# A change to a kernel

A Trainium2 kernel in raw Bass. Each change is traced through the code before it is run; then its result is given, and at the end why.

## The inputs

From the reference program:

~~~python
D_MODEL = 1024
BATCH = 1
SEQ = 256
DEPTH = 1
HG_HEADS = 4
HG_DK = 128
HG_DV = 128
HG_KEY_WIDTH = HG_HEADS * HG_DK
HG_WIDTH = HG_HEADS * HG_DV
HG_CHUNK = 64
MB_HEADS = 8
MB_DH = 64
MB_WIDTH = MB_HEADS * MB_DH
MB_BLOCK = 256
MB_TOPK = 3
MB_QCHUNK = 16
REL_BUCKETS = 32
REL_MAX_DIST = 128
N_GROUPS = 4
EXPERTS_PER_GROUP = 8
N_EXPERTS = N_GROUPS * EXPERTS_PER_GROUP
TOP_K = 2
EXPERT_HIDDEN = 512
MOE_BLOCK = 128
DN_ALPHA = (2.0 * DEPTH) ** 0.25
DN_BETA = (8.0 * DEPTH) ** -0.25
NORM_EPS = 1e-5
IN_SIZES = (HG_KEY_WIDTH, HG_KEY_WIDTH, HG_WIDTH, HG_WIDTH, MB_WIDTH, MB_WIDTH, MB_WIDTH, D_MODEL, D_MODEL)
IN_COLS = sum(IN_SIZES)
DEPTH_2 = 2
N_MIXERS = 4
N_META = 16
Q_BLOCK = 128
EPS = 1e-6
POOL_WINDOWS = (2, 4, 8, 16)
N_POOL_GROUPS = len(POOL_WINDOWS)
POOL_GROUP = D_MODEL // N_POOL_GROUPS
N_HEADS = 16
HEAD_DIM = D_MODEL // N_HEADS
MLA_HEADS = 16
MLA_Q_RANK = 384
MLA_KV_RANK = 256
MLA_NOPE = 64
MLA_ROPE = 32
MLA_V = 64
ROPE_THETA = 10000.0
def setup_inputs(seed=0):
    out = dict(first_inputs(seed))
    for name, value in second_inputs(seed + 1).items():
        if name != "x":
            out[name + "_2"] = value
    return out
def setup_inputs(seed=0):
    import zlib
    import numpy as np
    out = dict(_drawn_inputs(seed))
    spreads = {}
    factors = {'b_in': 3.787,
     'lb_logits': 5.752,
     'hg_norm_g': 3.24,
     'rel_bias': 3.893,
     'b_group': 4.096,
     'b_expert': 7.213,
     'ln2_b': 13.742,
     'norm_mix_2': 3.107,
     'norm_ffn_2': 3.443,
     'pool_scale_2': 3.699,
     'final_norm_2': 8.03}
    for name, (base, spread) in spreads.items():
        noise = np.random.default_rng([zlib.crc32(name.encode()), seed]).standard_normal(out[name].shape)
        drawn = base * np.exp(spread * noise) if base else spread * noise
        out[name] = __import__('jax').numpy.asarray(drawn.astype(out[name].dtype))
    for name, factor in factors.items():
        out[name] = (out[name] * factor).astype(out[name].dtype)
    return out
~~~

## The kernel

This version passes the check below. Parts that the changes do not touch are left out, as marked.

~~~python
import math
import numpy as np
import concourse.bass as bass
from concourse import mybir
F32 = mybir.dt.float32
F32R = mybir.dt.float32r
U32 = mybir.dt.uint32
I32 = mybir.dt.int32
ALU = mybir.AluOpType
ACT = mybir.ActivationFunctionType
AX = mybir.AxisListType.X
D = 1024
S = 256
NMETA = 16
L = S + NMETA
DFF = 2816
ALPHA = 2.0 ** 0.25
KEEP = 32
GR = 4 * KEEP
NE = 32
OVR = S - KEEP
# ... lines 22 to 43 left out
def shape_constants():
# ... lines 45 to 61 left out
    put("slot", 2 * KEEP * np.arange(16)[None, :] + KEEP * (p[:, None] >= 64) + p[:, None] % KEEP)
# ... lines 63 to 86 left out
class Sems:
    def __init__(self, nc, names):
        self.by = {n: nc.alloc_semaphore(n) for n in names.split()}
    def __getattr__(self, name):
        return self.by[name]
class Bag:
    pass
class Chain:
    def __init__(self, sem):
        self.sem, self.n = sem, 0
    def __call__(self, instr):
        instr.then_inc(self.sem, 1)
        self.n += 1
        return self.n
# ... lines 101 to 107 stand in the diff
        return w[rows[0]:rows[1], c0:c0 + n].rearrange("(c p) n -> p c n", p=128)
    win = t["w_in"]
    for nm in ("f", "q", "i", "mq", "mk", "mv", "g"):
        c0 = {"q": 0, "f": 512, "i": 1024, "g": 1536, "mq": 2048, "mk": 2560, "mv": 3072}[nm]
        w, c = (512, 4) if nm in ("i", "mv") else (256, 8)
        for j in range(2):
            units.append((nm, j, win[c0 // 256 + j].rearrange("p (c n) -> p c n", c=c), w, c))
    for nm, c0 in (("ga", 3584), ("gb", 4608)):
        for j in range(4):
            units.append((nm, j, win[c0 // 256 + j].rearrange("p (c n) -> p c n", c=8), 256, 8))
    for nm in ("w_proj_a", "w_proj_b"):
        for j in range(2):
            units.append((nm, j, tcols(t[nm], (0, 512), 512 * j, 512), 512, 4))
# ... lines 121 to 127 stand in the diff
    def dn(e):
        for j in range(2):
            units.append(("dn", (e, j), pair(t["w_down"][e], j), 1024, 2))
    for e in range(NE):
        gu(e)
        if e:
            dn(e - 1)
    dn(NE - 1)
    def ffn_units(i):
        for f in range(11):
            units.append(("fg", (i, f), tcols(t["ffn_w_gate"][i], (0, D), 256 * f, 256), 256, 8))
            units.append(("fu", (i, f), tcols(t["ffn_w_up"][i], (0, D), 256 * f, 256), 256, 8))
# ... lines 140 to 157 left out
def memory(nc, t):
    K = Bag()
    K.t = t
    base = (nc.sbuf_base + 63) // 64 * 64
    KB = 1024
    A0 = 105 * KB
    def sb(name, cols, at, dt=F32, rows=128):
        return nc.alloc_sbuf_tensor_at(name, [rows, cols], dt, offset=base + at)
    def view(x, off, dims, p0=0, rows=128):
        a = x[:, :]
        w = a.ap[0][0]
        return bass.AP(tensor=a.tensor, offset=p0 * w + off, ap=[[w, rows]] + [list(v) for v in dims])
    PS = nc.alloc_psum_tensor("PS", [128, 4096], F32)
    def bank(b, off, *dims, p0=0, rows=128):
        return view(PS, 512 * b + off, dims, p0, rows)
    K.sb, K.view, K.bank = sb, view, bank
    K.raw = [sb(f"raw{i}", 2048, 8 * KB * i) for i in range(RN)]
    K.hi = [sb(f"hi{i}", 2048, 48 * KB + 8 * KB * i, F32R) for i in range(HN)]
    K.lo = [sb(f"lo{i}", 2048, 72 * KB + 8 * KB * i, F32R) for i in range(HN)]
    K.cm = sb("cm", CMW, 96 * KB)
    K.pc = sb("pc", PCW, 96 * KB + 7936)
    K.small = sb("small", 128, 96 * KB + 7936 + 512)
    K.flag = sb("flag", 8, 96 * KB + 7936 + 1024, U32)
    def con(name, off=0, w=None, p0=0, rows=128):
        o, cw = CM[name]
        return view(K.cm, o + off, [[1, w or cw]], p0, rows)
    def par(name, i=0, w=1):
        return view(K.pc, PC[name][0] + i, [[1, w]])
    K.con, K.par = con, par
    K.sm = lambda o, w=1: view(K.small, o, [[1, w]])
# ... lines 188 to 193 left out
    K.XH, K.XL = area("XH", 2048, F32R), area("XL", 2048, F32R)
    K.QT, K.BT, K.KT, K.VA, K.GT = (area(n, 1024) for n in ("QT", "BT", "KT", "VA", "GT"))
    K.MQ, K.MK, K.MV = (area(n, 1024) for n in ("MQ", "MK", "MV"))
    K.SGA, K.SGB = area("SGA", 2048), area("SGB", 2048)
    K.DE = [area("D0", 1024), area("D1", 1024)]
    at -= 4096
    K.SL = area("SL", 1024)
    K.QE, K.KE = area("QE", 1024), area("KE", 1024)
    K.AA0, K.AA1 = area("AA0", 1024), area("AA1", 512)
    K.TT = [area(f"TT{i}", 512) for i in range(2)]
    K.PT = area("PT", 768)
    at = A0 + 97 * KB + 512
    K.BIA = area("BIA", 1024)
    K.rowp = area("rowp", NL, rows=1)
    assert at <= 207 * KB, at
    K.SCN = sb("SCN", 1024, A0 + 4 * (2048 * 2 + 1024 * 8 + 4096 + 1024))
    K.xraw = sb("xraw", 2048, A0 + 4 * (2048 * 2 + 1024 * 8))
    K.hot = sb("hot", 384, A0 + 4 * (2048 * 3 + 1024 * 8), rows=33)
    K.rbs = sb("rbs", 8, A0 + 4 * (2048 * 3 + 1024 * 8) + 1536, rows=33)
    K.wtab = sb("wtab", 384, A0 + 4 * (2048 * 3 + 1024 * 8) + 1600, rows=8)
    K.d_tab = nc.dram_tensor("d_tab", (8, 384), F32).ap()
    K.d_o = nc.dram_tensor("d_o", (NE * OVR, D), F32).ap()
    K.OT = sb("OT", 1024, A0 + 4 * (2048 * 2 + 1024 * 8 + 4096))
    K.OAH = sb("OAH", 1024, A0 + 4 * (2048 * 2), F32R)
    K.OAL = sb("OAL", 1024, A0 + 4 * (2048 * 2 + 1024), F32R)
    K.OBH = sb("OBH", 1024, A0 + 4 * (2048 * 2 + 2048), F32R)
    K.OBL = sb("OBL", 1024, A0 + 4 * (2048 * 2 + 3072), F32R)
    K.xtok = sb("xtok", 2048, A0 + 4 * (2048 * 3 + 1024 * 8 + 2048 + 2048))
    K.MXH = sb("MXH", 2048, A0, F32R)
    K.MXL = sb("MXL", 2048, A0 + 8192, F32R)
    K.LG = sb("LG", 1024, A0 + 92 * KB)
    K.LBT = sb("LBT", 1024, A0 + 88 * KB)
    K.WR = sb("WR", 8 * NL, A0 + 96 * KB)
    K.WRG = sb("WRG", 16 * NL, A0 + 28 * KB + 512)
    K.S12 = sb("S12", 2 * NL, A0 + 31 * KB + 640)
    K.X1 = sb("X1", 2048, A0 + 56 * KB)
    K.RTR = sb("RTR", 1024, A0 + 24 * KB)
    K.ST = sb("ST", 64, A0 + 28 * KB)
    K.X1T = sb("X1T", 2048, A0 + 48 * KB)
    K.UI = sb("UI", 64, A0 + 28 * KB + 256, U32)
    K.rt = lambda o, *d: view(K.RTR, o, list(d))
    K.XS = [sb(f"XS{i}", 8 * GR, A0 + (48 + 4 * i) * KB) for i in range(2)]
    K.SS = [sb(f"SS{i}", 2 * GR, A0 + (96 + i) * KB) for i in range(2)]
    K.WS = [sb(f"WS{i}", GR, A0 + 98 * KB + 512 * i) for i in range(2)]
    K.DSTB = sb("DSTB", 512, A0 + 99 * KB)
    K.T1 = sb("T1", 256, A0 + 101 * KB, rows=64)
    K.HT = [sb("HT", 128, A0 + 30 * KB + 512)] * (NE - 1) + [sb("HTL", 128, A0 + 31 * KB + 64)]
    masks = 96 * KB + 4 * CM["masks"][0]
    K.Y = sb("Y", 1024, masks, F32R)
    K.DIA = sb("DIA", 512, masks)
    K.SEL = sb("SEL", 256, A0 + 24 * KB + 2880, F32R)
    K.SF = sb("SF", 2 * GR, A0 + 28 * KB + 512)
    K.SW = sb("SW", 2 * GR, A0 + 29 * KB + 512)
    K.DG = sb("DG", 8, A0 + 31 * KB)
    K.AI = sb("AI", 128, A0 + 31 * KB + 64)
    K.PM = sb("PM", POOLW, A0 + 40 * KB + 512)
    K.LROW = sb("LROW", 2048, A0 + 64 * KB, rows=1)
    K.LGB = sb("LGB", 2048, A0 + 16 * KB)
    K.MT = sb("MT", 1024, A0 + 80 * KB, rows=NMETA)
    K.GUW = sb("GUW", 8192, A0 + 64 * KB)
    K.DNW = sb("DNW", 4096, A0 + 32 * KB)
    K.XG = sb("XG", 8 * OVR, A0 + 16 * KB)
    K.OVS = sb("OVS", 2 * OVR, A0)
    K.OVT = sb("OVT", 512, A0 + 2 * KB)
    K.OVG = sb("OVG", 512, A0 + 4 * KB)
    K.OVY = sb("OVY", 512, A0 + 6 * KB)
    K.OVX = sb("OVX", OVR, A0 + 8 * KB)
    K.RO = [sb(f"RO{n}", 1024, A0 + 64 * KB + 4 * KB * n) for n in range(4)]
    K.RZ = sb("RZ", 1024, A0 + 80 * KB)
    K.SCR = sb("SCR", 1024, A0 + 72 * KB)
    K.PW = sb("PW", 2048, A0)
    K.UR = sb("UR", 2048, A0 + 48 * KB)
    K.MW = sb("MW", 16 * NMETA, A0 + 84 * KB)
    K.MU = sb("MU", 256, A0 + 85 * KB)
    K.PMM = sb("PMM", 8 * NMETA, A0 + 45 * KB, rows=NMETA)
    K.MTT = sb("MTT", 8 * NMETA, A0 + 46 * KB)
    K.MM = sb("MM", 16 * NMETA, A0 + 46 * KB + 512)
    K.HH = sb("HH", 8 * L, A0 + 32 * KB)
    K.AH = sb("AH", 8 * L + 128, A0, F32R)
    K.AL = sb("AL", 8 * L + 128, A0 + 9 * KB, F32R)
    K.RS = sb("RS", L, A0 + 18 * KB)
    K.SQ1 = sb("SQ1", L, A0 + 18 * KB + 1088)
    K.SQS = sb("SQS", L, A0 + 18 * KB + 2176)
    K.AM = sb("AM", 128 + AW, A0 + 22 * KB)
    K.AMR = sb("AMR", 128 + AW, A0 + 22 * KB, F32R)
    K.FH = sb("FH", 22 * L, A0 + 41 * KB, F32R)
    K.FL = sb("FL", 22 * L, A0 + 41 * KB + 88 * L, F32R)
    K.XF = sb("XF", 8 * L, A0 + 41 * KB + 88 * L + 56 * L)
    K.F2 = [sb(f"F2{i}", 4 * L, A0 + 41 * KB + 2 * 88 * L + 16 * L * i) for i in range(2)]
    assert 41 * KB + 2 * 88 * L + 32 * L <= 102 * KB
    K.Q2 = sb("Q2", 8 * S, A0 + 41 * KB)
    K.K2 = sb("K2", 8 * 384, A0 + 49 * KB)
    K.V2 = sb("V2", 3072, A0 + 61 * KB)
    K.VP = sb("VP", 256, masks)
    K.SELV = sb("SELV", NMETA, masks + 1024)
    K.LA = sb("LA", 8 * 32, masks + 2048)
    K.EE = [sb(f"EE{i}", 2 * AW, A0 + 73 * KB + 8 * AW * i) for i in range(2)]
    K.PP = [sb(f"PP{i}", 2 * AW, A0 + 73 * KB + 8 * AW * (2 + i)) for i in range(2)]
    K.PL = [sb(f"PL{i}", 2 * AW, A0 + 73 * KB + 8 * AW * (2 + i), F32R) for i in range(2)]
    K.PH = [sb(f"PH{i}", 2 * AW, A0 + 25 * KB + 256 + 8 * AW * i, F32R) for i in range(2)]
    K.LAT = sb("LAT", 256, A0 + 24 * KB + 256, F32R)
    K.OH2 = sb("OH2", 8 * S, A0 + 86 * KB, F32R)
    K.OL2 = sb("OL2", 8 * S, A0 + 94 * KB, F32R)
    K.GN = sb("GN", 1024, A0 + 97 * KB)
    K.SCQ = sb("SCQ", 2048, A0)
    K.OUTB = sb("OUTB", 2048, A0 + 22 * KB)
    K.hc = lambda x, k, n=1: view(x, L * k, [[1, n * L]])
    K.tc = lambda x, k, q0=0: view(x, L * k + q0, [[1, L - q0]])
    K.pm = lambda off, w, rows=128: view(K.PM, off, [[1, w]], rows=rows)
    K.two = lambda x: view(x, 0, [[AW, 2], [1, AW]])
    K.units = weight_units(t)
    K.NU = len(K.units)
    K.at = {(u[0], u[1]): i for i, u in enumerate(K.units)}
    K.E0, K.P0 = K.at["gu", (0, 0)], K.at["pw", 0]
    E0, P0 = K.E0, K.P0
    spare = [sb(f"spare{i}", 2048, A0 + off * KB) for i, off in enumerate((40, 80, 64, 32, 16, 0, 8, 72, 88))]
    halves = [sb(f"half{i}", 2048, 48 * KB + 8 * KB * off) for i, off in enumerate((0, 3, 1, 4, 2, 5))]
# ... lines 311 to 326 stand in the diff
            x, name = K.raw[(i - P0 - 1) % RN], f"raw{(i - P0 - 1) % RN}"
        count[name] = count.get(name, 0) + 1
        K.rbuf[i], K.filled[i], K.slot_before[i] = x, (name, 16 * count[name]), last.get(name)
        last[name] = i
    K.lent_left = E0 + LENT
    K.last_half = ("early6", 16 * (count["early6"] + 1))
    K.direct = [0, 1, *range(E0, P0 + 1), P0 + 2]
    K.kept = [K.at["qkv", (2, j)] for j in range(4)]
    K.split = [i for i in range(K.NU) if i not in K.direct]
    K.hi_at = {i: n + 1 for n, i in enumerate(K.split)}
    K.lo_at = K.hi_at
    K.pj = {0: ("a0", 2), 1: ("a0", 4)}
# ... lines 339 to 349 left out
def bank_left(e, K, S, u):
# ... lines 351 to 353 left out
    elif who == "a":
# ... lines 355 to 357 left out
def stationary(pe, K, i, o, m, ks, xh, xl, start=True, stop=True, before=None, c0=0):
    h, l, n = K.hi[i % HN], K.lo[i % HN], K.units[i][3]
    w = lambda x, c: K.view(x, n * c + 128 * m, [[1, 128]])
    for c, k in enumerate(ks, c0):
# ... lines 362 to 364 left out
        pe.matmul(o, w(h, c), xl(k), start=False, stop=False)
        r = pe.matmul(o, w(l, c), xh(k), start=False, stop=stop and c == c0 + len(ks) - 1)
    return r
def moving(pe, K, i, o, ks, xh, xl, start=True, stop=True, c0=0):
    h, l, n = K.hi[i % HN], K.lo[i % HN], K.units[i][3]
    for c, k in enumerate(ks, c0):
        pe.matmul(o, xh(k), K.view(h, n * c, [[1, n]]), start=start and c == c0, stop=False)
        pe.matmul(o, xl(k), K.view(h, n * c, [[1, n]]), start=False, stop=False)
        r = pe.matmul(o, xh(k), K.view(l, n * c, [[1, n]]), start=False, stop=stop and k == ks[-1])
    return r
def pe_mixers(pe, K, S):
    view, bank, con = K.view, K.bank, K.con
# ... lines 377 to 386 stand in the diff
                              start=k == 0 and m == 0, stop=k == 7, skip_group_check=True)
        r.then_inc(S.unit, 1)
        loaded(pe, K, S, 1)
        for k in range(8):
            for m in range(2):
                r = pe.matmul(bank(1, 256 * m, [1, 256]), view(K.rbuf[1], 256 * k + 128 * m, [[1, 128]]), view(K.xraw, 256 * k, [[1, 256]]),
                              start=k == 0 and m == 0, stop=k == 7, skip_group_check=True)
        r.then_inc(S.unit, 1)
    def project_t(u, mid=None):
        lo_done(pe, K, S, u)
        if u == 2:
            pe.wait_ge(S.xl, 2)
# ... lines 399 to 442 left out
    first()
# ... lines 444 to 470 left out
    def moba_scores(g):
# ... lines 472 to 475 left out
        for a in range(2):
            p0 = 64 * a
            mq = lambda i: view(K.MQ, 256 * g + 128 * i, [[1, 128]], p0, 64)
            pe.matmul(bank(3 + a, 0, [1, 128]), mq(0), view(K.MK, 256 * g, [[1, 128]], p0, 64), start=True, stop=True)
            r = pe.matmul(bank(3 + a, 128, [1, 256]), mq(1), view(K.MK, 256 * g, [[1, 256]], p0, 64), start=True, stop=True)
# ... lines 481 to 492 left out
    def moba_pv(g):
# ... lines 494 to 500 left out
        for a in range(2):
            h = 2 * g + a
            pe.matmul(bank(7, 0, [1, 256], p0=64 * a, rows=64), view(K.MV, 64 * h, [[1, 64]]), view(K.PT, 384 * a, [[1, 256]]), start=True, stop=False)
            r = pe.matmul(bank(7, 128, [1, 128], p0=64 * a, rows=64), view(K.MV, 512 + 64 * h, [[1, 64]]), view(K.PT, 384 * a + 256, [[1, 128]]),
# ... lines 505 to 512 left out
    for w in range(2):
        src = ((K.OAH, K.OAL), (K.OBH, K.OBL))[w]
        for j in range(2):
# ... lines 516 to 521 left out
            elif w == 0:
# ... lines 523 to 526 left out
            for m in range(4):
                r = stationary(pe, K, i, bank(b + m // 2, 256 * (m % 2), [1, 256]), m, range(4),
                               lambda k: view(src[0], 256 * k, [[1, 256]]), lambda k: view(src[1], 256 * k, [[1, 256]]))
# ... lines 530 to 532 left out
    def out_tile(j, i, c0=0, c1=4):
# ... lines 534 to 545 left out
        elif j == 3 and i == 0:
# ... lines 547 to 567 left out
def turn_rows(pe, K, S, n, i, k0, k1):
    pe.wait_ge(S.x1_r, n + 1)
    for k in range(k0, k1):
        r = pe.transpose(K.bank(2 * i, 128 * k, [1, 128]), K.view(K.X1, 1024 * i + 128 * k, [[1, 128]]), K.con("ident"))
# ... lines 572 to 600 left out
GB, DB, PB = 4, 6, 7
def down_bank(e):
    return DB if e < NE - 1 else GB + e % 2 - 1
# ... lines 604 to 609 left out
def pe_experts(pe, K, S, e0, e1):
    view, bank, con = K.view, K.bank, K.con
    def gather(g, n):
# ... lines 613 to 617 left out
            else:
                pe.wait_ge(S.warm, 2)
            if n < 4:
                pe.wait_ge(S.x1_dve, 2 if n < 2 else 3)
        else:
            pe.wait_ge(S.sel, g)
            pe.wait_ge(S.xs, gathered(g, n))
        if n == (4 if g == 0 else 2):
            pe.wait_ge(S.sw, g + 1)
            for i in range(2):
                r = pe.matmul(bank(b, 0, [1, GR]), con("ones"), view(K.SW, GR * i, [[1, GR]]), start=i == 0, stop=i == 1)
        else:
# ... lines 630 to 636 stand in the diff
        pe.wait_ge(S.hm, e + 1)
        for c in range(2):
            r = pe.transpose(bank(GB + e % 2, 64 * c, [1, 64]), view(K.T1, c, [[2, 128]], rows=64), con("ident", w=64, rows=64))
        r.then_inc(S.tr, 1)
# ... lines 641 to 646 stand in the diff
        for j in range(4):
            if e == 1 and j == 2:
                turn(0)
            if e == NE - 1 and j == 2:
                first_means()
            i = K.at["gu", (e, j)]
            loaded(pe, K, S, i)
            if j == 0 and e >= 2:
                pe.wait_ge(S.ht, e - 1)
            elif j == 0:
                if e:
                    pe.wait_ge(S.xs, 5)
                else:
                    pe.wait_ge(S.dve_step, STEP["count"])
# ... lines 661 to 667 stand in the diff
    def down(e):
        for j in range(2):
            i = K.at["dn", (e, j)]
            if i == K.P0 - 1:
                pe.wait_ge(S.by[K.last_half[0]], K.last_half[1])
            else:
                loaded(pe, K, S, i)
            if j == 0:
                pe.wait_ge(S.ht, e + 1)
                if 0 < e < NE - 1:
                    pe.wait_ge(S.y_lo, 4 * e)
                elif e == 0:
                    pe.wait_ge(S.xs, 5)
# ... lines 681 to 687 stand in the diff
        pe.wait_ge(S.pick, q + 1)
        for i in range(2):
            for c in range(2):
                r = pe.matmul(bank(2 * i + c, 0, [1, 512]), view(K.SEL, 128 * i, [[1, 128]]), view(K.Y, 512 * c, [[1, 512]]),
                              start=False, stop=False, skip_group_check=True)
            r.then_inc(S.comb, 1)
    def last_combine():
        pe.wait_ge(S.pick, 16)
        for c in range(2):
            pe.wait_ge(S.y_lo, 4 * NE - 2 + 2 * c)
            for i in range(2):
                pe.matmul(bank(2 * i + c, 0, [1, 512]), view(K.SEL, 128 * i, [[1, 128]]), view(K.Y, 512 * c, [[1, 512]]),
# ... lines 700 to 708 left out
    def first_units():
# ... lines 710 to 712 left out
        for c in range(2):
            for g in range(4):
                r = pe.matmul(bank(PB, 0, [1, 256], p0=32 * g, rows=32), view(K.MW, 2 * NMETA * (2 * g + c), [[1, 2 * NMETA]]),
                              view(K.PW, 256 * (2 * g + c), [[1, 256]]), start=c == 0, stop=c == 1)
        r.then_inc(S.um_pe, 1)
    def fill(n):
        for _ in range(n):
            pe.matmul(bank(GB + 1, 0, [1, 256]), con("ident"), view(K.cm, 0, [[1, 256]]), start=True, stop=True)
# ... lines 721 to 723 left out
    for e in range(e0, e1):
# ... lines 725 to 732 left out
        if e == 2:
            pe.wait_ge(S.act_step, STEP["rows"])
            for i in range(2):
                for c in range(2):
                    pe.matmul(bank(2 * i + c, 0, [1, 512]), K.AI[:, :], view(K.X1, 1024 * i + 512 * c, [[1, 512]]), start=True, stop=False,
# ... lines 738 to 756 left out
        elif e == NE - 1:
# ... lines 758 to 769 left out
def pe_columns(pe, K, S, ni, b, tiles):
    sq_done(pe, S, ni)
    for n, (p0, w) in enumerate(tiles):
        r = pe.matmul(K.bank(b, n, [1, 1], rows=w), K.view(K.SQS, p0, [[1, w]]), K.con("ones", w=1), start=True, stop=True)
# ... lines 774 to 776 left out
def pe_second(pe, K, S):
    view, bank, con, tc, pm = K.view, K.bank, K.con, K.tc, K.pm
    def turn(i, h):
# ... lines 780 to 785 left out
        for k in range(4 * h, 4 * h + 4):
            r = pe.transpose(bank(4, 128 * k, [1, 128]), view(K.X1, 1024 * i + 128 * k, [[1, 128]]), con("ident"))
# ... lines 788 to 839 left out
def pe_ffn(pe, K, S, i, q0):
# ... lines 841 to 847 left out
    def bank_free(f, b):
# ... lines 849 to 853 left out
        elif i == 0:
            if b < 2:
                pe.wait_ge(S.ur, 4)
            elif b in (4, 5):
# ... lines 858 to 860 left out
        elif b < 4:
# ... lines 862 to 871 left out
    for f in range(11):
        b = lambda which, m: 2 * (f % 2) + 4 * which + m
        units = [K.at[nm, (i, f)] for nm in ("fg", "fu")]
        if f == 0 and i == 0:
            lo_done(pe, K, S, units[0])
            loaded(pe, K, S, units[1])
            for k in range(8):
# ... lines 879 to 886 left out
                for m in range(2):
                    if k == 0:
                        bank_free(f, b(1, m))
                    r = pe.matmul(bank(b(1, m), 0, [1, w]), view(K.rbuf[units[1]], 256 * k + 128 * m, [[1, 128]]), tc(K.XF, k),
# ... lines 891 to 893 left out
            continue
        for which, n in enumerate(units):
            lo_done(pe, K, S, n)
            if f == 0 and which == 0:
# ... lines 898 to 904 left out
                continue
# ... lines 906 to 916 left out
    for c in range(4):
        b0 = 2 * (c % 2)
        for k3 in range(3):
# ... lines 920 to 922 left out
            for m in range(2):
                if k3 == 0 and c < 2:
                    pe.wait_ge(S.f_gate, 11 * i + 11 - c)
                elif k3 == 0:
                    pe.wait_ge(S.hu, 8 * (2 * i + 1) + 2 * (c - 2) + m + 1)
                r = stationary(pe, K, n, bank(b0 + m, 0, [1, w]), m, ks, lambda k: view(K.FH, w * k, [[1, w]]),
                               lambda k: view(K.FL, w * k, [[1, w]]), start=k3 == 0, stop=k3 == 2,
                               before=hidden if c == 0 and m == 0 else None)
                if k3 == 2 and m == 0:
                    r.then_inc(S.fd, 1)
            r.then_inc(S.unit, 1)
def last_bank(i, h):
    return (2, 3, 6, 7)[2 * i + h]
def pe_last_down(pe, K, S):
    view, bank = K.view, K.bank
    units = [K.at["fd", (1, t)] for t in range(11)]
    def chunk(t, c, i, halves):
        n, k = units[t], 2 * t + c
# ... lines 941 to 947 stand in the diff
    def ready(t):
        lo_done(pe, K, S, units[t])
        pe.wait_ge(S.f_lo, 11 + t + 1)
    pe.wait_ge(S.f_gate, 21)
    pe.wait_ge(S.f_up, 21)
    pe.wait_ge(S.hu, 24)
    for i in range(2):
        for k in range(8):
            pe.matmul(bank(last_bank(i, k // 4), 128 * (k % 4), [1, 128]), view(K.HH, L * k + NMETA + 128 * i, [[1, 128]]), K.con("ident"),
                      is_transpose=True, start=k % 4 == 0, stop=False, skip_group_check=True)
    for t in range(9):
        ready(t)
# ... lines 960 to 983 left out
def chunk_left(e, S, i, j, m):
# ... lines 985 to 987 left out
    elif t - 2 >= 21:
        e.wait_ge(S.wo_out, t - 2 - 21 + 1)
    else:
# ... lines 991 to 993 left out
        elif c == 6:
# ... lines 995 to 997 left out
def pe_attention(pe, K, S):
# ... lines 999 to 1002 left out
    def qkv(i, j):
        n = K.at["qkv", (i, j)]
        lo_done(pe, K, S, n)
        if i < 2:
            q0, w = (NMETA, S_) if i == 0 else (0, L)
            for m in range(2):
                if j:
                    chunk_left(pe, S, i, j, m)
                elif i == 0:
# ... lines 1012 to 1024 left out
        for v in range(3):
            if j:
                chunk_left(pe, S, i, j, v)
            elif v == 0:
                pe.wait_ge(S.pool_step, STEP["pads"])
            elif v == 2:
# ... lines 1031 to 1035 left out
    def last_values(n, b):
        pe.wait_ge(S.dve_step, STEP["last"])
        for c in range(2):
            for g in range(4):
                k = 2 * g + c
                r = pe.matmul(bank(b, 0, [1, 256], p0=32 * g, rows=32), view(K.LA, 32 * k, [[1, 32]]), view(K.rbuf[n], 256 * k, [[1, 256]]),
# ... lines 1042 to 1076 left out
    def out(g):
# ... lines 1078 to 1085 left out
        for n, (k0, q0, wd, c) in enumerate(ATILES):
            for w in range(2):
                r = pe.matmul(bank(bo, q0, [1, wd], p0=64 * w, rows=64), view(K.V2, 1024 * n + 64 * (2 * g + w), [[1, 64]]),
# ... lines 1089 to 1092 left out
    def wo(j):
# ... lines 1094 to 1096 left out
        for m in range(2 if j < 4 else 8):
# ... lines 1098 to 1100 left out
            elif m < 2:
                pe.wait_ge(S.wo_out, 7 + m)
            elif m < 4:
# ... lines 1104 to 1135 left out
def loaded(e, K, S, i):
    name, n = K.filled[i]
    e.wait_ge(S.by[name], n)
def left(e, K, S, i):
    if K.P0 < i <= K.P0 + HN:
        e.wait_ge(S.unit, K.P0)
    elif i >= HN:
        e.wait_ge(S.unit, i - HN + 1)
def round_hi(act, K, S, i):
    n = K.units[i][3] * K.units[i][4]
    loaded(act, K, S, i)
    left(act, K, S, i)
    act.copy(K.view(K.hi[i % HN], 0, [[1, n]]), K.view(K.rbuf[i], 0, [[1, n]])).then_inc(S.hi, 1)
def round_part(act, K, S, i, n, of):
    w = 2048 // of
    part = lambda x: K.view(x, w * n, [[1, w]])
    loaded(act, K, S, i)
    left(act, K, S, i)
    r = act.copy(part(K.hi[i % HN]), part(K.rbuf[i]))
    if n == of - 1:
        r.then_inc(S.hi, 1)
def act_mixers(act, K, S):
# ... lines 1158 to 1165 stand in the diff
    def gates_f(u):
        act.wait_ge(S.unit, u + 1)
        if u == 0:
            act.wait_ge(S.pc, 16)
            act.wait_ge(S.lb, 3)
        for m in range(2):
            h = 2 * u + m
            act.activation(view(K.BT, 256 * h, [[1, 256]]), bank(u, 256 * m, [1, 256]), ACT.Sigmoid, bias=par("b_in", 4 + h))
            act.activation(view(K.KT, 256 * h, [[1, 256]]), bank(u, 256 * m, [1, 256]), ACT.Sigmoid, bias=sm(32 + h), scale=-1.0).then_inc(S.f_sig, 1)
    def evacuate(u, x, bcol, func):
        act.wait_ge(S.unit, u + 1)
        j = K.units[u][1]
# ... lines 1178 to 1180 left out
    def level(n):
# ... lines 1182 to 1187 left out
        elif n == 1:
# ... lines 1189 to 1194 left out
    def project(u):
        if u + 2 < K.E0:
# ... lines 1197 to 1200 left out
        elif nm == "mq":
            evacuate(u, K.MQ, 16, ACT.Identity)
        elif nm == "mk":
            evacuate(u, K.MK, 20, ACT.Identity)
        elif nm == "g":
            evacuate(u, K.GT, 12, ACT.Silu)
        elif nm == "ga":
            evacuate(u, K.SGA, 28, ACT.Sigmoid)
        elif nm == "gb":
# ... lines 1210 to 1264 left out
    row = lambda src: bass.AP(tensor=src.tensor, offset=src.offset, ap=[[0, 128], [1, 1024]])
# ... lines 1266 to 1300 left out
def act_experts(act, K, S, e0, e1):
    view, bank = K.view, K.bank
    def gather(g, n):
        act.wait_ge(S.gat, gathered(g, n) + 1)
        b = gather_bank(g, n)
        if n == (4 if g == 0 else 2):
            if g >= 2:
                act.wait_ge(S.ht, 4 * (g - 1))
            o, w = K.WS[g % 2][:, :], GR
        else:
            if g >= 2 and n == 0:
                act.wait_ge(S.unit, K.at["gu", (4 * (g - 2) + 3, 3)] + 1)
            w = (2 if g == 0 else 4) * GR
            o = view(K.XS[g % 2], w * n, [[1, w]])
        act.copy(o, bank(b, 0, [1, w])).then_inc(S.xs, 1)
    def gate(e):
        act.wait_ge(S.unit, K.at["gu", (e, 3)] + 1)
        if e:
            act.wait_ge(S.tr, e)
        act.activation(K.T1[:, :], bank(GB + e % 2, 0, [1, 256], rows=64), ACT.Silu).then_inc(S.silu, 1)
    def store(e):
# ... lines 1322 to 1324 left out
        for c in range(4):
            act.copy(view(K.Y, 256 * c, [[1, 256]], 64 * (e % 2), KEEP), bank(down_bank(e), 0, [1, 256], p0=32 * c, rows=KEEP)).then_inc(S.y_hi, 1)
# ... lines 1327 to 1336 left out
    for e in range(max(e0, 1), e1):
# ... lines 1338 to 1353 left out
        elif e == NE - 2:
            act.activation(K.MT[:, :], K.MT[:, :], ACT.Copy, scale=view(K.small, 83, [[1, 1]], rows=NMETA)).then_inc(S.um, 1)
        elif e == NE - 1:
# ... lines 1357 to 1360 left out
def late_tile(K, n):
    t = K.t
    x, off, rows, w, src = ((K.LROW, 0, 1, 1024, t["ln2_g"]), (K.LROW, 1024, 1, 1024, t["ln2_b"]), (K.MT, 0, NMETA, D, t["meta"]),
                            (K.MTT, 0, 128, 8 * NMETA, t["metaT"]), (K.PMM, 0, NMETA, 8 * NMETA, t["poolm"]))[n]
    if len(src.shape) == 1:
        src = src.rearrange("(o n) -> o n", o=1)
    return K.view(x, off, [[1, w]], rows=rows), src
def act_late(act, K, S, n):
    dst, src = late_tile(K, n)
    act.dma_start(dst, src).then_inc((S.ln2, S.ln2, S.mt, S.hm_t, S.hm_t)[n], 16)
# ... lines 1371 to 1373 left out
def act_half_squares(act, K, S, i, h):
    act.activation(K.view(K.SCR, 512 * h, [[1, 512]]), K.view(K.X1, 1024 * i + 512 * h, [[1, 512]]), ACT.Square, scale=1.0 / 32,
# ... lines 1376 to 1387 left out
def act_second(act, K, S, out):
    view, bank, par, hc = K.view, K.bank, K.par, K.hc
    rows = lambda i: view(K.X1, 1024 * i, [[1, 1024]])
# ... lines 1391 to 1393 left out
    def units(i, n):
        if i and n:
            act.wait_ge(S.unit, K.P0 + 1)
# ... lines 1397 to 1399 left out
    loaded(act, K, S, K.P0)
# ... lines 1401 to 1404 left out
    for n in range(2):
        round_part(act, K, S, K.P0 + 1, n, 4)
# ... lines 1407 to 1411 left out
    round_part(act, K, S, K.P0 + 1, 2, 4)
# ... lines 1413 to 1416 left out
    round_part(act, K, S, K.P0 + 1, 3, 4)
# ... lines 1418 to 1484 left out
def act_attention(act, K, S):
# ... lines 1486 to 1489 left out
    def values(j):
        for v in range(3):
            x = bank(chunk_bank(2, j, v), 0, [1, 256])
            if v == 2:
# ... lines 1494 to 1497 left out
                continue
# ... lines 1499 to 1534 left out
    for v, (p0, w) in enumerate(((0, 128), (128, 128), (256, 16))):
# ... lines 1536 to 1565 left out
def rest_lo(e, K, S, i):
    n = K.units[i][3] * K.units[i][4]
    loaded(e, K, S, i)
    e.wait_ge(S.hi, K.hi_at[i])
    left(e, K, S, i)
    r = e.tensor_tensor(K.view(K.lo[i % HN], 0, [[1, n]]), K.view(K.rbuf[i], 0, [[1, n]]),
                        K.view(K.hi[i % HN], 0, [[1, n]]).bitcast(F32), ALU.subtract)
    r.then_inc(S.lo, 1)
def dve_ahead(dve, K, S, i, end):
    if i + 2 < end:
        rest_lo(dve, K, S, i + 2)
def dve_mixers(dve, K, S, own):
    view, bank, sm, par, con = K.view, K.bank, K.sm, K.par, K.con
    half = lambda x, n: view(x, 1024 * n, [[1, 1024]])
# ... lines 1580 to 1587 stand in the diff
    dve.tensor_tensor(sm(0, 4), par("lb", 0, 4), par("lb", 4, 4), ALU.max).then_inc(S.lb, 1)
    dve.wait_ge(S.lb, 1)
    dve.tensor_tensor(sm(4, 4), par("lb", 0, 4), sm(0, 4), ALU.subtract)
    dve.tensor_tensor(sm(8, 4), par("lb", 4, 4), sm(0, 4), ALU.subtract).then_inc(S.lb, 1)
    dve.tensor_scalar(sm(32, 4), par("b_in", 4, 4), -1.0, None, ALU.mult).then_inc(S.lb, 1)
    dve.wait_ge(S.act_step, STEP["lb_exp"])
    dve.tensor_tensor(sm(20, 4), sm(12, 4), sm(16, 4), ALU.add).then_inc(S.lb, 1)
    dve.wait_ge(S.lb, 4)
    dve.reciprocal(sm(20, 4), sm(20, 4)).then_inc(S.lb, 1)
    dve.wait_ge(S.lb, 5)
    dve.tensor_tensor(sm(LB, 4), sm(12, 4), sm(20, 4), ALU.mult)
    dve.tensor_tensor(sm(OLB, 4), sm(16, 4), sm(20, 4), ALU.mult).then_inc(S.lb, 1)
    def gates_f(u):
# ... lines 1601 to 1608 left out
    def project(u):
        dve_ahead(dve, K, S, u, K.E0)
# ... lines 1611 to 1690 left out
    def moba_softmax(g):
# ... lines 1692 to 1707 left out
        dve_ahead(dve, K, S, 17 + g, K.E0)
# ... lines 1709 to 1717 left out
    for g in range(4):
        if g == 3:
            dve_ahead(dve, K, S, 21, K.E0)
# ... lines 1721 to 1753 left out
def dve_row_norm(dve, K, S, own, i, n, src, g, b, between=None):
    o = K.view(K.X1, 1024 * i, [[1, 1024]])
    st = lambda c, w: K.view(K.ST, 32 * i + c, [[1, w]])
    for c in range(2):
        r = dve.bn_stats(st(6 * c, 6), src(512 * c, 512))
# ... lines 1759 to 1767 left out
    a = own(dve.scalar_tensor_tensor(o, src(0, 1024), st(12, 1), g, ALU.subtract, ALU.mult))
# ... lines 1769 to 1775 left out
def group_rows(e, K, S, own, g):
    view, rt = K.view, K.rt
    iota = K.con("iota", w=GR)
    s, f = ([view(x, GR * i, [[1, GR]]) for i in range(2)] for x in (K.SS[g % 2], K.SF))
    d = (lambda i, c: rt(DST + 2 * i + c, [1, 1])) if g == 0 else (lambda i, c: view(K.DG, 2 * i + c, [[1, 1]]))
    if g:
        a = own(e.tensor_scalar(view(K.DG, 0, [[1, 4]]), rt(DST, [1, 4]), float(-GR * g), None, ALU.add))
# ... lines 1783 to 1790 left out
def group_weights(e, K, S, own, g):
    view, rt = K.view, K.rt
    iota = K.con("iota", w=GR)
    f, w = ([view(x, GR * i, [[1, GR]]) for i in range(2)] for x in (K.SF, K.SW))
# ... lines 1795 to 1802 left out
def dve_router(dve, K, S, own):
    view, bank, rt, UI = K.view, K.bank, K.rt, K.UI
    st = lambda i, c, w=1: view(K.ST, 32 * i + c, [[1, w]])
    rows = lambda i, c, w: view(K.X1, 1024 * i + c, [[1, w]])
# ... lines 1807 to 1890 left out
    dve.tensor_scalar(rt(OV, [1, 4]), rt(RA, [1, 4]), float(KEEP), None, ALU.is_ge)
    a = own(dve.scalar_tensor_tensor(rt(DP, [1, 4]), rt(EF, [1, 4]), float(KEEP), rt(RA, [1, 4]), ALU.mult, ALU.add))
# ... lines 1893 to 1908 left out
    group_weights(dve, K, S, own, 0).then_inc(S.sw, 1)
# ... lines 1910 to 1912 left out
    dve.tensor_scalar(rt(OVM, [1, 4]), rt(RA, [1, 4]), float(KEEP), None, ALU.is_lt)
    a = own(dve.scalar_tensor_tensor(rt(OD, [1, 4]), rt(EF, [1, 4]), float(OVR), rt(RA, [1, 4]), ALU.mult, ALU.add))
    own.wait(dve, a)
    a = own(dve.scalar_tensor_tensor(rt(OD, [1, 4]), rt(OD, [1, 4]), float(-KEEP), rt(OV, [1, 4]), ALU.add, ALU.mult))
# ... lines 1917 to 1922 left out
    a = own(dve.tensor_scalar(rt(MAXC, [1, 1]), rt(MAXC, [1, 1]), float(KEEP), None, ALU.is_gt))
    own.wait(dve, a)
    dve.tensor_copy(view(K.flag, 0, [[1, 1]]), rt(MAXC, [1, 1])).then_inc(S.dve_step, 1)
def dve_experts(dve, K, S, own, e0, e1):
    view, bank = K.view, K.bank
    def gate(e):
        dve.wait_ge(S.silu, e + 1)
        dve.tensor_tensor(K.T1[:, :], K.T1[:, :], bank(GB + e % 2, 0, [1, 256], p0=64, rows=64), ALU.mult).then_inc(S.hm, 1)
    def store(e):
        if e >= 2:
            dve.wait_ge(S.comb, 2 * (e // 2))
        for c in range(4):
            dve.wait_ge(S.y_hi, 4 * e + c + 1)
            h, l = (view(K.Y, 256 * c, [[1, 256]], 64 * (e % 2) + KEEP * n, KEEP) for n in range(2))
            dve.tensor_tensor(l, bank(down_bank(e), 0, [1, 256], p0=32 * c, rows=KEEP), h.bitcast(F32), ALU.subtract).then_inc(S.y_lo, 1)
    def turn(e):
# ... lines 1939 to 1943 left out
        dve.tensor_tensor(view(K.HT[e], 0, [[KEEP, 4], [1, KEEP]]), bank(GB + e % 2, 0, [KEEP, 4], [1, KEEP]),
                          view(K.WS[g % 2], KEEP * (e % 4), [[0, 4], [1, KEEP]]), ALU.mult).then_inc(S.ht, 1)
# ... lines 1946 to 1959 left out
    for e in range(e0, e1):
# ... lines 1961 to 1972 left out
        if e % 4 == 0 and g + 1 < 8:
            dve.wait_ge(S.gat, gathered(g + 1))
            r, _ = group_rows(dve, K, S, own, g + 1)
            r.then_inc(S.sel, 1)
            group_weights(dve, K, S, own, g + 1).then_inc(S.sw, 1)
# ... lines 1978 to 1995 left out
def dve_second(dve, K, S, own):
# ... lines 1997 to 2000 left out
    def norm(i, between=None):
# ... lines 2002 to 2011 left out
        for c in range(2):
            o, gain, offset = (view(x, n + 512 * c, [[1, 512]]) for x, n in ((K.X1, 1024 * i), (K.LGB, 0), (K.LGB, 1024)))
# ... lines 2014 to 2022 left out
    rest_lo(dve, K, S, K.P0 + 1)
# ... lines 2024 to 2113 left out
def dve_attention(dve, K, S, own):
# ... lines 2115 to 2161 left out
    for v, w in enumerate((128, 128, 16)):
# ... lines 2163 to 2168 left out
    last = lambda x: view(x, 256, [[L, 8], [1, 32]]).bitcast(F32)
    dve.tensor_tensor(view(K.LA, 0, [[32, 8], [1, 32]]), last(K.AH), last(K.AL), ALU.add).then_inc(S.dve_step, 1)
# ... lines 2171 to 2262 left out
def pool_second(pool, K, S, own):
    loaded(pool, K, S, K.P0)
# ... lines 2265 to 2267 left out
    pool.wait_ge(S.unit, K.P0 + 1)
# ... lines 2269 to 2271 left out
    for ni in range(3):
        for k in range(8):
            pool_chunk(pool, K, S, own, ni, k, 0 if ni < 2 else NMETA)
        if ni == 1:
            pool.wait_ge(S.unit, K.at["qkv", (0, 0)])
            pool.memset(K.view(K.V2, 2048, [[1, 1024]]), 0.0).then_inc(S.pool_step, 1)
def sp_load(sp, K, S, i):
    n = K.slot_before[i]
    if n in K.direct or n in K.kept:
        sp.wait_ge(S.unit, n + 1)
    elif n is not None:
        lo_done(sp, K, S, n)
# ... lines 2284 to 2295 stand in the diff
        sp_load(sp, K, S, i)
    sp.wait_ge(S.mo_lo, 4)
    sp.wait_ge(S.mo_pv, 4)
    for i in range(7):
        sp_load(sp, K, S, K.E0 + i)
    sp.wait_ge(S.unit, 24)
    for i in range(7, 11):
        sp_load(sp, K, S, K.E0 + i)
    for i in range(11, 17):
        sp.wait_ge(S.unit, 28 + (i - 11) // 2)
        sp_load(sp, K, S, K.E0 + i)
    sp.wait_ge(S.unit, 30)
    for i in range(17, 19):
        sp_load(sp, K, S, K.E0 + i)
    sp.wait_ge(S.x1_r, 3)
# ... lines 2311 to 2323 stand in the diff
        sp.dma_start(K.view(K.rbuf[i], D * c, [[1, D]]), K.units[i][2][:, c, :]).then_inc(S.by[name], 16)
    sp_load(sp, K, S, K.P0)
    sp_load(sp, K, S, K.P0 + 1)
    sp.dma_start(K.PM[:, :], K.t["pool"]).then_inc(S.pm, 16)
    for i in range(K.P0 + 2, K.P0 + 1 + RN):
        sp_load(sp, K, S, i)
def sp_second(sp, K, S, out):
    for i in range(K.P0 + 1 + RN, K.NU):
        if i == K.at["fu", (1, 5)]:
            sp.wait_ge(S.unit, K.at["wo", 4] + 1)
            sp.dma_start(K.GN[:, :], bass.AP(tensor=K.t["fn"].tensor, offset=0, ap=[[0, 128], [1, 1024]])).then_inc(S.gn, 16)
        sp_load(sp, K, S, i)
    for n, (i, h) in enumerate(((0, 0), (0, 1), (1, 1))):
# ... lines 2337 to 2348 left out
def over_pe(pe, K, S):
    view, bank, con = K.view, K.bank, K.con
    pe.wait_ge(S.ov_sel, 1)
    for k in range(8):
        if k:
            pe.wait_ge(S.ov_x, k)
        for i in range(2):
            r = pe.matmul(bank(4, 0, [1, OVR]), view(K.X1, 1024 * i + 128 * k, [[1, 128]]), view(K.OVS, OVR * i, [[1, OVR]]), start=i == 0, stop=i == 1)
# ... lines 2357 to 2359 left out
    for n, (s0, w) in enumerate(OV_ROWS):
# ... lines 2361 to 2379 left out
def over_act(act, K, S):
# ... lines 2381 to 2384 left out
    for n, (s0, w) in enumerate(OV_ROWS):
        act.wait_ge(S.ov_mm, 9 + 4 * n)
        act.activation(view(K.OVG, 0, [[1, 512]], rows=w), bank(5, 0, [1, 512], rows=w), ACT.Silu).then_inc(S.ov_x, 1)
def over_dve(dve, K, S):
# ... lines 2389 to 2402 left out
    for n, (s0, w) in enumerate(OV_ROWS):
# ... lines 2404 to 2413 left out
def over_sp(sp, K, S, e):
    t, view = K.t, K.view
    sp.dma_start(view(K.GUW, 0, [[1024, 8], [1, 1024]]), t["w_gate_up"][bass.ds(e, 1)].rearrange("o (c p) n -> p (o c) n", p=128)).then_inc(S.ov_w, 16)
    sp.dma_start(view(K.DNW, 0, [[1024, 4], [1, 1024]]), t["w_down"][bass.ds(e, 1)].rearrange("o (c p) n -> p (o c) n", p=128)).then_inc(S.ov_w, 16)
    for n, (s0, w) in enumerate(OV_ROWS):
# ... lines 2419 to 2456 left out
for _names in ("tab_mm s12_mm wo_half rank_mm count_mm rows_mm", "lb_exp f_log g_exp e_exp rows amr",
               "blank scan tab_out s12 g_dif hot2 e_dif dst sel0 count diag row near pad sel_v last", "zero wrg pads v_zero"):
    STEP.update({n: i + 1 for i, n in enumerate(_names.split())})
NAMES = """
unit hi lo warm pe_step act_step dve_step pool_step dve_own pool_own act_own early0 early1 early2 early3 early4 early5 early6 early7 early8 half0 half1 half2 half3 half4 half5
raw0 raw1 raw2 raw3 raw4 raw5 pc scn rows hot cm tab tt0 tt1 xt ln1 wr pm ln2 mt hm_t am outs
# ... lines 2463 to 2465 left out
sel sw gat xs silu hm tr ht y_hi y_lo pick comb lg2 lgb ov_sel ov_own ov_mm ov_x ov_dve ov_w ov_y ov_g ov_end
# ... lines 2467 to 2494 left out
def layout(inputs):
# ... lines 2496 to 2504 left out
    a = {
        "x": x,
        "xT": x[0].T.reshape(8, 128, S).transpose(1, 0, 2).reshape(128, 2048),
# ... lines 2508 to 2516 left out
        "w_gate_up": g["w_gate_up"][0], "w_down": g["w_down"][0],
# ... lines 2518 to 2533 left out
~~~

## The check

Each version is built for the chip and then run in the instruction-level simulator with its race detector on. The run must end, and the outputs must be finite and agree with the reference within bounds. A version can fail by a data race, a semaphore race, a deadlock, NaN or inf, wrong values, a read of memory that it has not written, or a refusal by the build. The simulator fills memory that was never written with NaN and refuses most reads of bytes that still belong to an earlier tile.

## Change 1, to the kernel above

~~~diff
--- before.py
+++ after.py
@@ -101,7 +101,8 @@
     def wait(self, e, n):
         e.wait_ge(self.sem, n)
 RN, HN = 6, 3
-LENT = 7 * 21
+TWICE = 2 * 21
+LENT = TWICE + 5 * 20
 def weight_units(t):
     units = []
     def tcols(w, rows, c0, n):
@@ -121,7 +122,7 @@
     for j in range(4):
         units.append(("w_out", j, tcols(t["w_out"], (512 * (j // 2), 512 * (j // 2) + 512), 512 * (j % 2), 512), 512, 4))
     def pair(w, j):
-        return w[256 * j:256 * j + 256, :].rearrange("(p c) n -> p c n", c=2)
+        return w[512 * (j // 2):512 * (j // 2) + 512, :].rearrange("(p c) n -> p c n", c=4)[:, 2 * (j % 2):2 * (j % 2) + 2, :]
     def gu(e):
         for j in range(4):
             units.append(("gu", (e, j), pair(t["w_gate_up"][e], j), 1024, 2))
@@ -311,16 +312,38 @@
     early = [(x, f"early{i}") for i, x in enumerate(spare)]
     own = [(K.raw[i], f"raw{i}") for i in range(RN)] + [(halves[i], f"half{i}") for i in range(6)]
     ring = early[:4] + own[:3] + early[4:5] + own[3:] + early[5:]
+    twos = [("early3", "early0"), ("raw0", "raw1"), ("raw2", "raw3"), ("raw4", "raw5"), ("half0", "half2"), ("half4", "half1"), ("half3", "half5"),
+            ("early6", "early4"), ("early2", "early7"), ("early1", "early8")]
+    at_base = (A0 + 32 * KB, 0, 16 * KB, 32 * KB, 48 * KB, 64 * KB, 80 * KB, A0 + 8 * KB, A0 + 64 * KB, A0 + 80 * KB)
+    wide = [sb(f"wide{i}", 4096, a) for i, a in enumerate(at_base)]
+    K.fours = {}
+    def fours(i):
+        name, (e, j), *_ = K.units[i]
+        w = (t["w_gate_up"] if name == "gu" else t["w_down"])[e]
+        return w[256 * j:256 * j + 512, :].rearrange("(p c) n -> p (c n)", c=4)
     K.rbuf, K.filled, K.slot_before = {}, {}, {}
-    count = {f"early{i}": 1 for i in range(8)}
+    K.first = dict.fromkeys(range(E0, P0), 0)
+    count = {f"early{i}": 1 for i in (0, 1, 4, 5)}
     last = {"raw0": 0}
     for i in range(1, K.NU):
         if i < E0:
             x, name = K.raw[i % RN], f"raw{i % RN}"
-        elif i < E0 + LENT:
+        elif i < E0 + TWICE:
             x, name = ring[(i - E0) % len(ring)]
+        elif i < P0 - 2:
+            n = (i - E0 - TWICE) // 2
+            n = n % 10 if i < E0 + LENT else 1 + (n - (LENT - TWICE) // 2) % 6
+            lower, upper = twos[n]
+            if (i - E0) % 2 == 0:
+                count[lower] = count.get(lower, 0) + 1
+                K.fours[i] = fours(i)
+                K.slot_before[i] = max(last[lower], last[upper])
+                for k, name in enumerate((lower, upper)):
+                    K.rbuf[i + k], K.first[i + k], K.filled[i + k] = wide[n], 2048 * k, (lower, 16 * count[lower])
+                    last[name] = i + k
+            continue
         elif i < P0:
-            x, name = own[(i - E0 - LENT) % len(own)]
+            x, name = own[4 + i - (P0 - 2)]
         elif i == P0:
             x, name = K.PW, "early5"
         else:
@@ -377,10 +400,10 @@
     xh = lambda k: view(K.XH, 256 * k, [[1, 256]])
     xl = lambda k: view(K.XL, 256 * k, [[1, 256]])
     def first():
-        quarters = ((S.early0, S.early4), (S.early1, S.early5), (S.early2, S.early6), (S.early3, S.early7))
+        come = ((S.early0, S.early4), (S.early1, S.early5))
         for k in range(8):
-            if k % 2 == 0:
-                for n in quarters[k // 2]:
+            if k % 4 == 0:
+                for n in come[k // 4]:
                     pe.wait_ge(n, 16)
             for m in range(2):
                 r = pe.matmul(bank(0, 256 * m, [1, 256]), view(K.raw[0], 256 * k + 128 * m, [[1, 128]]), view(K.xraw, 256 * k, [[1, 256]]),
@@ -630,7 +653,7 @@
             w = 2 if g == 0 else 4
             for k in range(w * n, w * n + w):
                 for i in range(2):
-                    r = pe.matmul(bank(b, GR * (k % w), [1, GR]), view(K.X1, 1024 * i + 256 * (k // 2) + k % 2, [[2, 128]]),
+                    r = pe.matmul(bank(b, GR * (k % w), [1, GR]), view(K.X1, 1024 * i + 512 * (k // 4) + k % 4, [[4, 128]]),
                                   view(K.SS[g % 2], GR * i, [[1, GR]]), start=i == 0, stop=i == 1)
         r.then_inc(S.gat, 1)
     def turn(e):
@@ -641,6 +664,10 @@
     def quarters(b, x, w, first, last):
         for c in range(4):
             r = pe.matmul(bank(b, 0, [1, 256], p0=32 * c, rows=32), x, view(w[0], w[1] + 256 * c, [[1, 256]]), start=first, stop=last)
+        return r
+    def parities(b, x, w, first, last):
+        for c in range(4):
+            r = pe.matmul(bank(b, 0, [1, 256], p0=32 * c, rows=32), x, view(w[0], w[1] + 512 * (c // 2) + c % 2, [[2, 256]]), start=first, stop=last)
         return r
     def up(e):
         g = e // 4
@@ -661,7 +688,7 @@
             for kk in range(2):
                 k = 2 * j + kk
                 pe.wait_ge(S.xs, gathered_chunk(g, k))
-                r = quarters(GB + e % 2, view(K.XS[g % 2], GR * k + KEEP * (e % 4), [[1, KEEP]]), (K.rbuf[i], 1024 * kk), k == 0, k == 7)
+                r = parities(GB + e % 2, view(K.XS[g % 2], GR * k + KEEP * (e % 4), [[1, KEEP]]), (K.rbuf[i], K.first[i] + 1024 * kk), k == 0, k == 7)
             r.then_inc(S.unit, 1)
             if e == 0 and j < 2:
                 gather(0, j + 2)
@@ -681,7 +708,7 @@
             for kk in range(2):
                 if kk and i == K.P0 - 1:
                     loaded(pe, K, S, i)
-                r = quarters(down_bank(e), view(K.HT[e], 64 * kk + KEEP * j, [[1, KEEP]]), (K.rbuf[i], 1024 * kk), j == 0 and kk == 0, j == 1 and kk == 1)
+                r = quarters(down_bank(e), view(K.HT[e], 64 * j + KEEP * kk, [[1, KEEP]]), (K.rbuf[i], K.first[i] + 1024 * kk), j == 0 and kk == 0, j == 1 and kk == 1)
             r.then_inc(S.unit, 1)
     def combine(q):
         pe.wait_ge(S.y_lo, 8 * q + 8)
@@ -941,7 +968,7 @@
         fh, fl = (view(x, S_ * k + 128 * i, [[1, 128]]) for x in (K.FH, K.FL))
         h, l = K.hi[n % HN], K.lo[n % HN]
         for p in halves:
-            for a, (x, y) in enumerate(((fh, h), (fh, l), (fl, h))):
+            for a, (x, y) in enumerate(((fh, h), (fl, h), (fh, l))):
                 r = pe.matmul(bank(last_bank(i, p), 0, [1, 512]), x, view(y, D * c + 512 * p, [[1, 512]]),
                               start=False, stop=k == 21 and a == 2, skip_group_check=True)
         return r
@@ -1158,8 +1185,7 @@
     view, bank, sm, par, t = K.view, K.bank, K.sm, K.par, K.t
     half = lambda x, n: view(x, 1024 * n, [[1, 1024]])
     for n in range(2):
-        for q in (S.early2, S.early3) if n else (S.early0, S.early1):
-            act.wait_ge(q, 16)
+        act.wait_ge(S.early1 if n else S.early0, 16)
         act.copy(half(K.XH, n), half(K.xraw, n)).then_inc(S.xh, 1)
     act.wait_ge(S.lb, 2)
     act.activation(sm(12, 8), sm(4, 8), ACT.Exp).then_inc(S.act_step, 1)
@@ -1580,8 +1606,7 @@
     LB, OLB = 24, 28
     dve.memset(view(K.PT, 0, [[1, 256]]), 0.0).then_inc(S.dve_step, 1)
     for n in range(2):
-        for q in (S.early2, S.early3) if n else (S.early0, S.early1):
-            dve.wait_ge(q, 16)
+        dve.wait_ge(S.early1 if n else S.early0, 16)
         dve.wait_ge(S.xh, n + 1)
         dve.tensor_tensor(half(K.XL, n), half(K.xraw, n), half(K.XH, n).bitcast(F32), ALU.subtract).then_inc(S.xl, 1)
     dve.wait_ge(S.pc, 16)
@@ -2284,12 +2309,15 @@
     name = K.filled[i][0]
     _, _, src, w, c = K.units[i]
     sp.dma_start(K.view(K.rbuf[i], 0, [[w, c], [1, w]]), src).then_inc(S.by[name], 16)
+def sp_two(sp, K, S, i):
+    sp.wait_ge(S.unit, K.slot_before[i] + 1)
+    sp.dma_start(K.view(K.rbuf[i], 0, [[1, 4096]]), K.fours[i]).then_inc(S.by[K.filled[i][0]], 16)
 def sp_first(sp, K, S):
     view, t = K.view, K.t
     _, _, w0, w, c = K.units[0]
-    for q, (sx, sw) in enumerate(((S.early0, S.early4), (S.early1, S.early5), (S.early2, S.early6), (S.early3, S.early7))):
-        sp.dma_start(view(K.xraw, 512 * q, [[1, 512]]), t["xT"][:, 512 * q:512 * q + 512]).then_inc(sx, 16)
-        sp.dma_start(view(K.raw[0], 512 * q, [[w, 2], [1, w]]), w0[:, 2 * q:2 * q + 2, :]).then_inc(sw, 16)
+    for q, (sx, sw) in enumerate(((S.early0, S.early4), (S.early1, S.early5))):
+        sp.dma_start(view(K.xraw, 1024 * q, [[1, 1024]]), t["xT"][:, 1024 * q:1024 * q + 1024]).then_inc(sx, 16)
+        sp.dma_start(view(K.raw[0], 1024 * q, [[w, 4], [1, w]]), w0[:, 4 * q:4 * q + 4, :]).then_inc(sw, 16)
     sp_load(sp, K, S, 1)
     sp.dma_start(K.pc[:, :], t["pc"]).then_inc(S.pc, 16)
     for i in range(2, K.E0):
@@ -2311,13 +2339,14 @@
     sp_load(sp, K, S, K.E0 + 19)
     sp.wait_ge(S.x1_dve, 3)
     sp_load(sp, K, S, K.E0 + 20)
-    for i in range(K.E0 + 21, K.E0 + LENT + 9):
+    for i in range(K.E0 + 21, K.E0 + TWICE):
         sp_load(sp, K, S, i)
+    for i in range(K.E0 + TWICE, K.E0 + LENT + 14, 2):
+        sp_two(sp, K, S, i)
 def sp_later(sp, K, S):
-    for i in range(K.E0 + LENT + 9, K.E0 + LENT + 13):
-        sp_load(sp, K, S, i)
-    for i in range(K.E0 + LENT + 13, K.P0 - 1):
-        sp_load(sp, K, S, i)
+    for i in range(K.E0 + LENT + 14, K.P0 - 2, 2):
+        sp_two(sp, K, S, i)
+    sp_load(sp, K, S, K.P0 - 2)
     i = K.P0 - 1
     sp.wait_ge(S.unit, K.slot_before[i] + 1)
     for c, name in enumerate((K.last_half[0], K.filled[i][0])):
~~~

### Trace

1. Hunks in order.
- `TWICE` = 42 is new; `LENT` goes from 147 to 142.
- `pair`: unit j gives partition p the rows 512(j//2)+4p+2(j%2)+{0,1}.
- `memory`: adds `twos`, ten `wide` tensors of 4096 fp32, `K.fours` and `K.first`; `count` starts at 1 only for early0, 1, 4, 5; the last two expert units use `own[4]`, `own[5]`.
- `first`: waits on two halves of `xraw` and `raw[0]`.
- `gather`: the stationary columns become 512(k//4)+k%4, step 4.
- `parities`: a new moving pattern with step 2, used by `up`.
- `down`: `HT` offset becomes 64j+32kk, with `K.first[i]` added.
- `chunk`: the three matmuls are reordered.
- `act_mixers`, `dve_mixers`: one wait per half.
- `sp_two` is new; `sp_first` and `sp_later` are re-ranged.

2. Do the wide tensors cover their named pairs? `spare` offsets give early0..8 = A0+40, 80, 64, 32, 16, 0, 8, 72, 88 KB. `halves` give half0..5 = 48, 72, 56, 80, 64, 88 KB.
- wide0 at A0+32: early3, early0. wide1..3 at 0, 16, 32 KB: raw0..5.
- wide4 at 48: half0, half2. wide5 at 64: half4, half1. wide6 at 80: half3, half5.
- wide7 at A0+8: early6, early4. wide8 at A0+64: early2, early7. wide9 at A0+80: early1, early8.
All ten match, and no new bytes are taken. early5 (A0+0) drops out after offset 41.

3. Unit parity. The experts hold 32×6 = 192 units, so P0 = E0+192. The order is gu0 (0–3), gu1 (4–7), dn0 (8, 9), gu2 (10–13) and so on, so even offsets have even j. `fours(i)` takes rows 256j..256j+512 with c=4, so partition p holds rows 256j+4p+{0..3}. Its first 2048 values equal `pair(w, j)` and the second 2048 equal `pair(w, j+1)`, which `K.first` = 0, 2048 addresses. Each partition's run is 16 KiB contiguous in DRAM.

4. Slot indices and waits. Offsets 42..141 give n = 0..49 mod 10. Offsets 142..189 give 1+(n−50)%6, wides 1..6. The pair at 142 uses wide1, last filled at n=41 (offsets 124, 125), and waits `S.unit` ≥ E0+126. That increment is attached to the last matmul of unit 125. The Trainium skill, "TensorE: Matmul & The Clock Gate", states that matmuls start and end in program order, so both units are fully read. At offset 42, `last["early3"]` and `last["early0"]` exist from the second ring pass (offsets 24, 21). Does any `last[...]` lookup fail? All 21 ring names are set twice, so none does. Offsets 190, 191 use raw4, raw5. wide3 is last used at n−50 = 20 (offsets 182, 183), so `slot_before` is E0+182 and E0+183, and both loads wait on `S.unit`.

5. Semaphore counts. Each wide load increments only `lower`, and both units wait for `16 * count[lower]`. One DMA is in flight per semaphore, because the next load waits on the PE. With `sp_first` no longer touching early2, 3, 6, 7, their counts start at 0, which matches. raw5's count is not bumped while it is `upper`, and no increment reaches it. early6 has ring uses at offsets 18 and 39, plus n = 7, 17, 27, 37, 47, so 7 uses. `last_half` = 16×8, met by the single extra DMA. early5: 1+2+1 (P0) = 4, reached by four DMAs.

6. Lent space. Previously the last lent unit was at offset 146; now early buffers end at n=49 (offset 141), and `K.lent_left = E0 + LENT` follows. The lines that use it are left out. `sp_first` ends at offset 154, whose wide1 load waits for unit 143. The old end was offset 155, waiting on unit 134 or later (155 − 147 = 8 maps to half2, last used at ring position 16 of pass 7, offset 142). The split point is therefore nearly unchanged. After P0, loads to raw[(i−P0−1)%6] wait only on `last[rawN]`, each the unit that reads those bytes. Unit P0 into `PW` waits on early5's last reader, as before. The `hi`/`lo` tensors alias the halves, and `left` waits for `S.unit` ≥ P0.

7. Head of the kernel. `come[0]` covers `xraw` columns 0..1023 and `raw[0]` chunks 0..3, which serve k = 0..3. `come[1]` serves k = 4..7. ACT and DVE half n wait on early0 or early1, the DMA that writes exactly that half. The dropped waits were on semaphores that no longer carry these loads. Can a later ring increment of early0 satisfy the wait for 16? That load is issued after `S.mo_pv` ≥ 4, well after these waits.

8. Contraction in `up`. Chunk k = 2j+kk holds weight rows 512(j//2)+4p+2(j%2)+kk = 512(k//4)+4p+k%4. The gather reads X1 columns 512(k//4)+k%4+4p, which agree. For k=7 the last column is 512+3+508 = 1023, in range. Do the g = 0 waits still cover the columns? Chunks 0..3 now touch columns 0..511 and chunks 4..7 touch 512..1023. n<2 (k = 0..3) waits `x1_dve` 2 and n≥2 waits 3. The union per pair of n is the same as before.

9. Hidden ordering. `parities` c=0, 1 put gate columns 2f and 2f+1 on partitions 0–31 and 32–63; c = 2, 3 do the same for the up half at 512. The largest read is 512+1+510 = 1023. So T1[32a+s, f] is hidden 2f+a. The transpose c reads T1 columns c+2p and writes bank column 64c+32a+s, holding hidden 2(2p+c)+a = 4p+2c+a. DVE's `turn` multiplies by `K.WS` with layout [KEEP, 4], so HT offset 64c+32a holds that value times its weight. `down` unit j, kk has rows 4p+2j+kk and reads `64 * j + KEEP * kk`: c=j, a=kk, which matches. The output columns stay contiguous through `quarters`. In the last unit, c=0 loads into columns 0..1023 under early6 and c=1 under raw5, each waited before its kk.

10. Legality. The moving operand is fp32 with free step 2, and the stationary has step 4 over 128 columns. Both are element steps within the row, and the Trainium skill, "SBUF — State Buffer", describes later dims as exactly such steps. `view` takes the row width from the tensor, 4096 for `wide`; the maximum offset is 2048+1024+1023 = 4095. The `chunk` reorder keeps the same three products, with `start=False` and `stop` on the last.

11. Weighing. Addresses, counts and the row permutation all agree on the printed lines. The riskiest new access is `sp_two` writing 16 KiB over two older slots. It is closed by `K.slot_before[i] = max(last[lower], last[upper])` with `sp.wait_ge(S.unit, K.slot_before[i] + 1)`. The remaining risk lies in the omitted users of `LENT`, `lent_left` and the early buffers. The forecast is a pass.

Verdict before the run: it passes the check (chance of passing: 80 in 100).

### Result

The version passed the check. It also gave the right result on a Trainium2 chip.

## Why change 1 passed

A near version read memory that it had not written, or went out of bounds:

~~~text
RuntimeError: Attempt to read data for sbuf tensor spare3_190 (id: 147) accessed memory that's potentially conflicting with
  - wide0_202 (line 166, 
~~~

From that version to this one (the hunks that bear on the fault; one other is left out):

~~~diff
--- before.py
+++ after.py
@@ -324,4 +323,5 @@
         return w[256 * j:256 * j + 512, :].rearrange("(p c) n -> p (c n)", c=4)
     K.rbuf, K.filled, K.slot_before = {}, {}, {}
+    K.first = dict.fromkeys(range(E0, P0), 0)
     count = {f"early{i}": 1 for i in (0, 1, 4, 5)}
     last = {"raw0": 0}
@@ -337,8 +337,8 @@
             if (i - E0) % 2 == 0:
                 count[lower] = count.get(lower, 0) + 1
-                K.wide[i] = wide[n], fours(i)
+                K.fours[i] = fours(i)
                 K.slot_before[i] = max(last[lower], last[upper])
                 for k, name in enumerate((lower, upper)):
-                    K.rbuf[i + k], K.filled[i + k] = K.place[name], (lower, 16 * count[lower])
+                    K.rbuf[i + k], K.first[i + k], K.filled[i + k] = wide[n], 2048 * k, (lower, 16 * count[lower])
                     last[name] = i + k
             continue
@@ -689,5 +689,5 @@
                 k = 2 * j + kk
                 pe.wait_ge(S.xs, gathered_chunk(g, k))
-                r = parities(GB + e % 2, view(K.XS[g % 2], GR * k + KEEP * (e % 4), [[1, KEEP]]), (K.rbuf[i], 1024 * kk), k == 0, k == 7)
+                r = parities(GB + e % 2, view(K.XS[g % 2], GR * k + KEEP * (e % 4), [[1, KEEP]]), (K.rbuf[i], K.first[i] + 1024 * kk), k == 0, k == 7)
             r.then_inc(S.unit, 1)
             if e == 0 and j < 2:
@@ -709,5 +709,5 @@
                 if kk and i == K.P0 - 1:
                     loaded(pe, K, S, i)
-                r = quarters(down_bank(e), view(K.HT[e], 64 * j + KEEP * kk, [[1, KEEP]]), (K.rbuf[i], 1024 * kk), j == 0 and kk == 0, j == 1 and kk == 1)
+                r = quarters(down_bank(e), view(K.HT[e], 64 * j + KEEP * kk, [[1, KEEP]]), (K.rbuf[i], K.first[i] + 1024 * kk), j == 0 and kk == 0, j == 1 and kk == 1)
             r.then_inc(S.unit, 1)
     def combine(q):
@@ -2312,6 +2312,5 @@
 def sp_two(sp, K, S, i):
     sp.wait_ge(S.unit, K.slot_before[i] + 1)
-    x, src = K.wide[i]
-    sp.dma_start(K.view(x, 0, [[1, 4096]]), src).then_inc(S.by[K.filled[i][0]], 16)
+    sp.dma_start(K.view(K.rbuf[i], 0, [[1, 4096]]), K.fours[i]).then_inc(S.by[K.filled[i][0]], 16)
 def sp_first(sp, K, S):
     view, t = K.view, K.t
~~~

The exposed place is the ten `wide` tensors, laid over bytes that already carry other names. `wide0` starts at A0+32 KB and spans `spare3` (early3) and `spare0` (early0). The deciding rule comes from the check and the message: the simulator refuses most reads under one tensor name of bytes last written under another, a matmul's operands here included.

The near version wrote the 4096 columns through `wide[n]` but set `K.rbuf[i + k]` to `K.place[name]`, so the PE read the old tensor. The message names this pair: a read of `spare3_190` conflicting with `wide0_202`. The reader is likely the `parities` matmul of offset 42, unit ("gu", (7, 2)), the first one filled by `sp_two`.

The passing version sets `K.rbuf[i + k], K.first[i + k]` to `wide[n], 2048 * k`. `sp_two` writes `K.view(K.rbuf[i], 0, [[1, 4096]])`, and `up` and `down` read at `K.first[i] + 1024 * kk`, so writer and reader use one name. Offsets 190 and 191 return to `raw4` and `raw5`, each rewritten under its own name before it is read.

Both names cover the same addresses under the same waits, so the near version would likely be harmless on a chip (not run).

The trace in hindsight. The forecast was right. Steps 2 to 5 (addresses, slot waits, counts) and 8 to 9 (row permutation) carried it. The trace missed the risk that the near version shows: steps 3 and 10 use `wide` and `K.first`, but never test that writer and reader share a tensor name, and step 11 names the `S.unit` wait instead.

Step 6 is false in "half2, last used at ring position 16 of pass 7, offset 142": half2 is position 13, offset 126+13 = 139.

Steps 6, 7 and 8 rested on left-out lines (users of `lent_left`, the increments of `S.mo_pv`, the meaning of `x1_dve`). The pass settles these for the check's inputs.

To carry over. When a change lays one wider tensor over existing buffers so that one DMA fills two slots, check that every reader of those bytes uses the tensor the DMA wrote, with the slot's offset added. Check also that an old name is rewritten before it is read again.
